# A change to a kernel

A Trainium2 kernel in raw Bass for eight cores. Each change is traced through the code before it is run; then its result is given, and at the end why.

## The inputs

From the reference program:

~~~python
D_MODEL = 1024
BATCH = 8
SEQ = 4096
DEPTH = 1
EPS = 1e-6
D_FF = 2816
CONV_CH = D_MODEL
CONV_WIDTH = 31
HEAD_DIM = 64
N_Q_HEADS = 16
N_KV_HEADS = 4
GROUP = N_Q_HEADS // N_KV_HEADS
WINDOW = 128
BLOCK = WINDOW
N_BUCKETS = 32
MAX_DISTANCE = 128
Q_W = N_Q_HEADS * HEAD_DIM
KV_W = N_KV_HEADS * HEAD_DIM
SPLITS = (2 * CONV_CH, Q_W, KV_W, KV_W, D_MODEL, D_MODEL)
IN_W = sum(SPLITS)
kernel_name = "hybrid_conformer_conv_swa_sink_macaron"
def setup_inputs(seed: int = 0) -> dict:
    key = jax.random.key(seed)
    ks = jax.random.split(key, 24)
    f32 = jnp.float32
    def w(k, shape, fan_in):
        return jax.random.normal(k, shape, f32) * (fan_in ** -0.5)
    def gain(k, n):
        return jnp.ones((n,), f32) + 0.01 * jax.random.normal(k, (n,), f32)
    return {
        "x": jax.random.normal(ks[0], (BATCH, SEQ, D_MODEL), f32),
        "ffn1_norm": gain(ks[1], D_MODEL),
        "ffn1_w_in": w(ks[2], (D_MODEL, 2 * D_FF), D_MODEL),
        "ffn1_w_out": w(ks[3], (D_FF, D_MODEL), D_FF),
        "mix_norm": gain(ks[4], D_MODEL),
        "w_in": w(ks[5], (D_MODEL, IN_W), D_MODEL),
        "conv_dw_kernel": w(ks[6], (CONV_WIDTH, CONV_CH), CONV_WIDTH),
        "conv_dw_bias": 0.01 * jax.random.normal(ks[7], (CONV_CH,), f32),
        "conv_ln_g": gain(ks[8], CONV_CH),
        "conv_ln_b": 0.01 * jax.random.normal(ks[9], (CONV_CH,), f32),
        "conv_w_proj": w(ks[10], (CONV_CH, D_MODEL), CONV_CH),
        "q_norm": gain(ks[11], HEAD_DIM),
        "k_norm": gain(ks[12], HEAD_DIM),
        "attn_sinks": jax.random.normal(ks[13], (N_Q_HEADS,), f32),
        "rel_bias": 0.1 * jax.random.normal(ks[14], (N_BUCKETS, N_Q_HEADS), f32),
        "attn_w_o": w(ks[15], (Q_W, D_MODEL), Q_W),
        "w_out": w(ks[16], (D_MODEL, D_MODEL), D_MODEL),
        "ffn2_norm": gain(ks[17], D_MODEL),
        "ffn2_w_in": w(ks[18], (D_MODEL, 2 * D_FF), D_MODEL),
        "ffn2_w_out": w(ks[19], (D_FF, D_MODEL), D_FF),
    }
~~~

## The kernel

This version passes the check below. Parts that the changes do not touch are left out, as marked.

~~~python
import math
from contextlib import ExitStack
import numpy as np
import concourse.bass as bass
import concourse.mybir as mybir
from concourse.bass_utils import run_bass_kernel_spmd
F32 = mybir.dt.float32
BF16 = mybir.dt.bfloat16
AF = mybir.ActivationFunctionType
ALU = mybir.AluOpType
S = 4096
D = 1024
DFF = 2816
FC = DFF // 128
KC = D // 128
EPS = 1e-6
CW = 31
T = 512
NT = S // T
QS = [(0, 6), (6, 12), (12, 17), (17, 22)]
NSLOT = 11
KB = 1024
FIRST = """p00 p01 t00 p02 t01 p03 t02 p10 t03 u00 p11 p12 u01 p13 t10 t11 t12 t13 u10 u11 u02 p20 u12 p21 t20 u03 p22 u13 t21 p23 u04 t22 u14
           t23 u20 p30 u05 t30 u21 p31 p32 u15 t31 u22 t32 p33 u23 u24 t33 u25 u30 u31 u32 u33 u34 u35"""
def ffn_steps(k):
    steps = []
    pend = None
    for s in range(2):
        for q, (f0, f1) in enumerate(QS):
            if k == 0 and s == 0 and q == 0:
                for w in FIRST.split():
                    i, n = int(w[1]), int(w[2])
                    steps.append(({"p": "pre", "t": "turn", "u": "up"}[w[0]], 0, 0, i, n))
                steps += [("down", 0, 0, i, 0) for i in range(4)]
                continue
            for i in range(4):
                steps += [("up", s, q, i, f) for f in range(f0, f1)]
                if pend is not None:
                    steps.append(pend)
                pend = ("down", s, q, i, 0)
    steps.append(pend)
    return steps if k else with_norms(steps)
def with_norms(steps):
    out, todo, made = [], [], []
    def spread(n):
        for _ in range(n):
            if todo:
                out.append(("sq",) + todo[0])
            if len(made) > 1 or (made and not todo):
                out.append(("nm",) + made.pop(0))
            if todo:
                made.append(todo.pop(0))
    for st in steps:
        out.append(st)
        if st[0] == "up":
            spread(2)
        elif st[0] == "down":
            todo += [(tag, s, i, tb) for tag, s, i in norms_after(*st[1:4]) for tb in range(4)]
    while todo or made:
        spread(1)
    return out
def norms_after(s, q, i):
    jobs = []
    if q == 3:
        jobs.append(("fin", s, i))
        if s == 0 and i > 0:
            jobs.append(("mk", 1, i - 1))
    if (s, q, i) == (1, 0, 0):
        jobs.append(("mk", 1, 3))
    return jobs
def conv_steps():
    def mix(one, other):
        out = []
        for n in range(max(len(one), len(other))):
            out += one[n:n + 1] + other[n:n + 1]
        return out
    def four(what, s, c):
        return [(what, s, c, i) for i in range(4)]
    seq = four("glu", 0, 0) + four("gate", 0, 0)
    for c in range(1, 8):
        seq += four("glu", 0, c) + mix(four("gate", 0, c), four("conv", 0, c - 1))
    seq += mix(four("glu", 1, 0), four("conv", 0, 7))
    seq += mix(four("gate", 1, 0), [("ln", 0, 0, 2), ("ln", 0, 2, 4)])
    seq += mix(four("glu", 1, 1), [("ln", 0, 4, 5), ("ln", 0, 5, 6)])
    seq += mix(four("gate", 1, 1), [("ln", 0, 6, 8), ("ln", 0, 8, 10)])
    seq += mix(four("glu", 1, 2), [("ln", 0, 10, 11), ("ln", 0, 11, 12)])
    seq += mix(four("gate", 1, 2), [("ln", 0, 12, 14), ("ln", 0, 14, 16)])
    convs = [("conv", 1, c, G) for c in range(8) for G in range(4)]
    ahead = [1, 1, 1, 2, 1, 2, 1, 2, 1, 2, 1, 2, 1, 1, 2, 1, 1, 2, 1, 1]
    for n in range(20):
        seq.append(("glu", 1, 3 + n // 4, n % 4))
        for _ in range(ahead[n]):
            seq.append(convs.pop(0))
    seq += mix(four("gate", 1, 3), convs)
    for k in range(4):
        seq += mix(four("gate", 1, 4 + k), [("ln", 1, 4 * k, 4 * k + 2), ("ln", 1, 4 * k + 2, 4 * k + 4)])
    return seq
def att_steps():
    fill = [
        ("o20 o21", "m00 o30 o31"),
        ("m10 q8 q0", "b8 q1 b0"),
        ("m20 q2 b1", "m01 q3 b2"),
        ("m11 v0 b3 q9", "m21 m30 b9"),
        ("m31 q4", "m40 v1 b4 m41"),
        ("m50 q5", "m51 b5 m60"),
        ("m61 q6 m70", "b6 m71 q7 v2"),
        ("v3 b7", "o00 o01 o10 o11"),
    ]
    steps = [("q", 0, 8), ("q", 0, 0), ("b", 0, 8), ("q", 0, 1), ("b", 0, 0), ("v", 0, 0), ("v", 0, 1), ("b", 0, 1), ("q", 0, 2),
             ("q", 0, 3), ("b", 0, 2), ("q", 0, 9), ("b", 0, 3), ("q", 0, 4), ("b", 0, 9), ("q", 0, 5), ("b", 0, 4), ("q", 0, 6),
             ("b", 0, 5), ("q", 0, 7), ("b", 0, 6), ("v", 0, 2), ("b", 0, 7), ("v", 0, 3)]
    last = None
    for t in range(NT):
        for k in range(8):
            steps.append(("sc", t, k))
            for part in range(2):
                for w in fill[k][part].split():
                    if w[0] in "qbv" and t + 1 < NT:
                        steps.append((w[0], t + 1, int(w[1:])))
                    back = t - 2 if w[0] == "o" and k == 0 else t - 1
                    if w[0] in "mo" and back >= 0:
                        steps.append((w[0], back, 2 * int(w[1]) + int(w[2])))
                if part == 0 and last is not None:
                    steps.append(("av",) + last)
            last = (t, k)
    steps.append(("av",) + last)
    steps += [("o", NT - 2, x) for x in range(4, 8)]
    tail_m = [("m", NT - 1, x) for x in range(16)]
    tail_o = [("o", NT - 1, x) for x in range(8)]
    return steps, tail_m, tail_o
def build():
    nc = bass.Bass("TRN2", target_bir_lowering=False, dynamic_dma_scratch_size=8192)
    es = ExitStack()
    def din(name, shape, dtype=F32):
        return nc.dram_tensor(name, shape, dtype, kind="ExternalInput").ap()
    def scr(name, shape, dtype):
        return nc.dram_tensor(name, shape, dtype).ap()
    x_d = din("x", [S, D])
    wu_d = [din("w1u", [FC, 128, 2048])]
    wd_d = [din("w1d", [FC, 128, D])]
    wu_d.append(din("w2u", [FC, 128, 2048]))
    wd_d.append(din("w2d", [FC, 128, D]))
    wb_d = din("wb", [16, 128, 2048])
    wq_d = din("wq", [6, 128, 2048])
    wm_d = din("wm", [8, 128, 2048])
# ... lines 146 to 158 left out
    out_d = nc.dram_tensor("out", [S, D], F32, kind="ExternalOutput").ap()
# ... lines 160 to 163 left out
    z_d = scr("z_s", [8, 128, 16, 256], BF16)
    cact_d = scr("cact_s", [S, D], BF16)
    sig_d = scr("sig_s", [NT, 16, 128, 512], F32)
    base = (nc.sbuf_base + 63) // 64 * 64
    def buf(name, kb, shape, dtype):
        off = base + int(kb * KB)
        n = int(np.prod(shape)) * (4 if dtype == F32 else 2)
        assert off % 64 == 0 and off + n <= nc.sbuf_usable_end, (name, off + n)
        return nc.alloc_sbuf_tensor_at(name, [128] + list(shape), dtype, offset=off)
    gA = buf("gA", 0, [D], F32)
    gB = buf("gB", 4, [D], F32)
# ... lines 175 to 193 left out
    cbias = buf("cbias", 104, [D], F32)
    so = [buf("so%d" % i, [108, 110, 112, 172, 174, 176, 178][i], [D], BF16) for i in range(7)]
    wG = [buf("wG%d" % i, 116 + 4 * i, [KC, 256], BF16) for i in range(4)]
    wS = [buf("wS%d" % i, 132 + 4 * i, [KC, 256], BF16) for i in range(3)]
    zfm = [buf("zfm%d" % i, 144 + 4 * i, [16, 128], BF16) for i in range(2)]
# ... lines 199 to 202 left out
    EB = [buf("EB%d" % i, 194 + 6 * i, [3, T], F32) for i in range(2)]
# ... lines 204 to 234 left out
    ps = es.enter_context(nc.psum_tensor("ps", [128, 8, 512], F32))
    def sem(name):
        return es.enter_context(nc.semaphore("s_" + name))
    def sems(name, n):
        return [sem("%s%d" % (name, i)) for i in range(n)]
    tp_done, upa_done, upb_done, dn_done = sem("tp"), sem("upa"), sem("upb"), sem("dn")
    glug_done, glua_done, gate_done, conv_done = sem("glug"), sem("glua"), sem("gate"), sem("conv")
    sc_done, av_done, q_done, b_done, v_done, m_done, o_done = [sem(n) for n in ("sc", "av", "q", "b", "v", "m", "op")]
    hact, silu, sqd, tanh = sem("hact"), sem("silu"), sem("sqd"), sem("tanh")
    lsilu, ebx = sem("lsilu"), sem("ebx")
    expd, qsq, rln, rsq, dln, den = [sem(n) for n in ("expd", "qsq", "rln", "rsq", "dln", "den")]
    hdve, mul, res, rsd, xnd = sem("hdve"), sem("mul"), sem("res"), sem("rsd"), sem("xnd")
    glud, cevd, std, agd, rvd, n1d, lnd, cst = [sem(n) for n in ("glud", "cevd", "std", "agd", "rvd", "n1d", "lnd", "cst")]
# ... lines 248 to 250 left out
    xo_dma, xt_dma = sems("xo", 4), sems("xt", 4)
    hB_dma, wG_dma, wS_dma, kk_dma = sems("hB", 5), sems("wG", 4), sems("wS", 3), sems("kk", 2)
    zo_dma, zi_dma, sig_dma, so_dma = sems("zo", 2), sems("zi", 4), sems("sig", 6), sems("so", 7)
# ... lines 254 to 257 left out
    F = [ffn_steps(0), ffn_steps(1)]
    UP, DN = {}, {}
    for k in range(2):
        for what, s, q, i, f in F[k]:
# ... lines 262 to 265 left out
    HIDPREV = {}
# ... lines 267 to 272 left out
    NRM = {}
# ... lines 274 to 276 left out
    for what, s, q, i, f in F[0]:
        if what == "sq":
            NRM[s, q, i, f] = len(NRM) + 1
    CONV = conv_steps()
    ACTN, TFFREE, SIG = {}, [], {}
    last_of = [None] * 6
    for what, s, c, i in CONV:
# ... lines 284 to 295 left out
    ATT, TAIL_M, TAIL_O = att_steps()
    MIX = ATT + F[1][:2] + TAIL_M + F[1][2:4] + TAIL_O + F[1][4:]
    RUN = {"sc": 0.5, "av": 1.0, "q": 1.75, "b": 0.3, "v": 0.9, "m": 1.75, "o": 1.75}
    STAY = {"sc": 2.8, "av": 4.5, "q": 7.0, "b": 1.2, "v": 1.5, "m": 1.5, "o": 1.5}
    NUM, BK, cnt, now, until = {}, {}, {}, 0.0, [0.0] * 8
    for st in MIX:
        if st[0] in ("up", "down"):
# ... lines 303 to 305 left out
        if st[0] in "mo" and st[1] == NT - 1:
# ... lines 307 to 323 left out
    def wait_all(e, some, value):
        for s_ in some:
            e.wait_ge(s_, value)
    def conv_out(e):
        for sl in range(7):
            e.wait_ge(so_dma[sl], 16 * ((6 if sl == 0 else 5 if sl < 3 else 0) + (3 if sl < 2 else 2)))
    def tensor(e):
        held = {}
        def room(b):
            if b in held:
                e.wait_ge(*held[b])
        def mm8(out, lhs, rhs, n=KC):
            for j in range(n):
                inst = e.matmul(out, lhs(j), rhs(j), start=j == 0, stop=j == n - 1)
            return inst
        def turn(i, tb):
            m = 4 * i + tb
            for q in range(2):
                b = 4 + 2 * q + tb % 2
                room(b)
                e.wait_ge(xnd, m + 1)
                for k in range(4):
                    inst = e.matmul(ps[:, b, 128 * k:128 * k + 128], xnA[m % 4][:, 512 * q + 128 * k:512 * q + 128 * k + 128], ident[:],
                                    start=True, stop=True)
                inst.then_inc(tp_done, 1)
                held[b] = ((hact, hdve)[q], m + 1)
        def ffn(k, steps):
            for what, s, q, i, f in steps:
                f0, f1 = QS[q] if what in ("up", "down") else (0, 0)
                if what == "turn":
                    turn(i, f)
                elif what == "up":
                    n, sl, h = UP[k, s, i, f], slots[k][f % NSLOT], hs[k][i]
                    if f == 0 and k == 1:
                        e.wait_ge(xt_dma[i], 64 + 16 * (s + 1))
                    elif f == 0 and s == 0:
                        e.wait_ge(hact, 4 * i + 4)
                        e.wait_ge(hdve, 4 * i + 4)
                    elif f == 0:
                        wait_all(e, xt_dma, 16 * (i + 1))
                    if i == 0:
                        e.wait_ge(wu_dma[sl], 16 * (4 * k + 2 * s + f // NSLOT + 1))
                    for b, c0, done, free in (((n - 1) % 2, 0, upa_done, silu), (2 + (n - 1) % 2, 128, upb_done, mul)):
                        room(b)
                        mm8(ps[:, b, :], lambda kc: wup[sl][:, kc, c0:c0 + 128], lambda kc: h[:, kc, :]).then_inc(done, 1)
                        held[b] = (free, n)
                elif what == "down":
                    r = HIDPREV[k, s, q, i][0]
                    hd = hidX if r < 0 else hidr[k][r]
                    e.wait_ge(mul, UP[k, s, i, f1 - 1])
                    if i == 0:
                        for f in range(f0, f1):
                            e.wait_ge(wd_dma[slots[k][f % NSLOT]], 16 * (4 * k + 2 * s + f // NSLOT + 1))
                    for tb in range(4):
                        for hf in range(2):
                            n = DN[k, s, q, i] - 7 + 2 * tb + hf
                            b = 4 + (n - 1) % 4
                            room(b)
                            mm8(ps[:, b, :], lambda j: hd[:, j, 128 * tb:128 * tb + 128],
                                lambda j: wdn[slots[k][(f0 + j) % NSLOT]][:, 512 * hf:512 * hf + 512], f1 - f0).then_inc(dn_done, 1)
                            held[b] = (res, n)
        e.wait_ge(cast_dma, 16)
        ffn(0, F[0])
        for what, s, c, i in CONV:
            g, t = 8 * s + c, 4 * s + i
            h = hB[t % 5]
            if what == "glu":
                w = wG[c % 4]
                if i == 0:
                    e.wait_ge(wG_dma[c % 4], 16 * (g // 4 + 1))
                if c == 0:
                    e.wait_ge(hB_dma[t % 5], 16 * (t // 5 + 1))
# ... lines 396 to 400 left out
                room(b)
                mm8(ps[:, b, :], lambda kc: w[:, kc, 128:256], lambda kc: h[:, kc, :]).then_inc(glua_done, 1)
                held[b] = (glud, 4 * g + i + 1)
            elif what == "gate":
# ... lines 405 to 412 left out
            elif what == "conv":
# ... lines 414 to 419 left out
                for gi in range(4):
                    for j in range(3):
                        inst = e.matmul(ps[:, b, gi * 128:gi * 128 + 128], zs[:, 4 * i + gi, 2 - j:130 - j], tp[:, gi, j, :],
                                        start=j == 0, stop=j == 2)
                inst.then_inc(conv_done, 1)
                held[b] = (cevd, n + 1)
        e.wait_ge(cst, 3)
        e.wait_ge(pcst, 3)
        for st in MIX:
# ... lines 429 to 447 left out
            elif what == "v":
                h = hMs[t == 1]
                mm8(ps[:, bk[0], 0:256], lambda kc: h[:, kc, 128 * u:128 * u + 128], lambda kc: wQ[5][:, kc, :]).then_inc(v_done, 1)
                held[bk[0]] = (vbd, n)
            elif what == "sc":
                blk, p, qn = 4 * t + u // 2, u % 2, qns[t % 2]
# ... lines 454 to 469 left out
                for j in range(4):
                    held[bk[j]] = (expd, 4 * (n - 1) + j + 1)
            elif what == "av":
                blk, p, p_ = 4 * t + u // 2, u % 2, pt[(n - 1) % 3]
# ... lines 474 to 477 left out
                def lhs(w, i, k, rr):
                    return ones[rr, :] if w else vb[rr, k, 64 * (2 * p + i):64 * (2 * p + i) + 64]
                for w in range(2):
                    for hf in range(lo, 2):
# ... lines 482 to 490 left out
                inst.then_inc(av_done, 1)
                held[bk[0]] = held[bk[1]] = (od, 2 * n)
            elif what == "m":
                fc, j = u // 2, u % 2
# ... lines 495 to 501 left out
                mm8(ps[:, bk[0], :], lambda kc: wM[fc][:, kc, c0:c0 + 128], lambda kc: src[:, kc, :]).then_inc(m_done, 1)
                held[bk[0]] = (mrg, n)
            else:
                tb, hf = u // 2, u % 2
# ... lines 506 to 509 left out
                mm8(ps[:, bk[0], :], lambda kc: mg[:, kc, 128 * tb:128 * tb + 128],
                    lambda kc: wO[kc // 2][:, kc % 2, 512 * hf:512 * hf + 512]).then_inc(o_done, 1)
                held[bk[0]] = (ores, n)
    def scalar(e):
        def square(x, junk, n):
            if n > 16:
                e.wait_ge(xnd, n - 16)
            if n > 1:
                e.wait_ge(sqd, n - 1)
            e.activation(out=junk, in_=x, func=AF.Square, scale=1.0 / 32, accum_out=ssum[:, (n - 1) % 16:(n - 1) % 16 + 1]).then_inc(sqd, 1)
        def turn(i, tb):
            e.wait_ge(tp_done, 2 * (4 * i + tb) + 1)
            e.activation(out=hs[0][i][:, 0:4, 128 * tb:128 * tb + 128], in_=ps[:, 4 + tb % 2, :].rearrange("p (k t) -> p k t", k=4),
                         func=AF.Copy).then_inc(hact, 1)
        def ffn(k, steps):
            for what, s, q, i, f in steps:
                if what == "pre":
                    e.wait_ge(x_dma[4 * i + f], 16)
                    square(xb[4 * i + f][:], junkA[:], 4 * i + f + 1)
                elif what == "turn":
                    turn(i, f)
                elif what == "up":
                    n = UP[k, s, i, f]
                    e.wait_ge(upa_done, n)
                    if k == 1 and n == UP[1, 0, 0, 0]:
                        e.wait_ge(ptd, 3 * 64)
                    if n > 4:
                        e.wait_ge(mul, n - 4)
                    e.activation(out=tfA[k][(n - 1) % 4][:], in_=ps[:, (n - 1) % 2, :], func=AF.Silu).then_inc(silu, 1)
                elif what == "sq":
                    tag, s1, i1, tb = s, q, i, f
                    if tag == "fin":
                        e.wait_ge(res, DN[k, s1, 3, i1] - 6 + 2 * tb)
                    else:
                        e.wait_ge(x_dma[4 * i1 + tb], 48)
                    square(xb[4 * i1 + tb][:], junkA[:], NRM[tag, s1, i1, tb])
        ffn(0, F[0])
        wait_all(e, xo_dma, 16 * 8)
        for what, s, c, i in CONV:
            g = 8 * s + c
            if what == "glu":
                n = ACTN["glu", 4 * g + i]
                e.wait_ge(glug_done, 4 * g + i + 1)
                if TFFREE[n]:
                    e.wait_ge(*TFFREE[n])
                e.activation(out=tfB[n % 6][:], in_=ps[:, n % 3, :], func=AF.Tanh, scale=0.5).then_inc(tanh, 1)
            elif what == "gate":
                for j in range(2):
                    n = ACTN["gate", 2 * (4 * g + i) + j]
                    e.wait_ge(gate_done, 2 * (4 * g + i) + j + 1)
                    if TFFREE[n]:
                        e.wait_ge(*TFFREE[n])
                    e.activation(out=tfB[n % 6][:], in_=ps[:, n % 3, :], func=AF.Tanh, scale=0.5).then_inc(tanh, 1)
                if (g, i) == (7, 3):
                    e.wait_ge(eb_dma, 32)
                    for j in range(2):
                        for k in range(3):
                            e.activation(out=EB[j][:, k, :], in_=EB[j][:, k, :], func=AF.Exp).then_inc(ebx, 1)
                    e.wait_ge(const_dma, 48)
                    e.activation(out=snk[:], in_=snk[:], func=AF.Exp).then_inc(ebx, 1)
            elif what == "ln":
                for r in range(c, i):
                    if s == 1 and r == 0:
                        e.wait_ge(conv_done, 64)
                    sl, use = (r % 3, r // 3) if s == 0 else (r % 7, r // 7 + (6 if r % 7 == 0 else 5 if r % 7 < 3 else 0))
                    e.wait_ge(lnd, 16 * s + r + 1)
                    if use:
                        e.wait_ge(so_dma[sl], 16 * use)
                    e.activation(out=so[sl][:], in_=y[:, r, :], func=AF.Silu).then_inc(lsilu, 1)
        for idx, st in enumerate(MIX):
            late = MIX[idx - 1] if idx else ("",)
            if late[0] == "av":
                n = NUM[late]
                d_ = tfM[(n - 1) % 4]
                e.wait_ge(dadd, 2 * n)
                e.activation(out=d_[:], in_=d_[:], func=AF.Ln).then_inc(dln, 1)
                e.wait_ge(dln, n)
                e.activation(out=d_[:], in_=d_[:], func=AF.Exp, scale=-1.0).then_inc(den, 1)
            elif late[0] == "o" and late[2] % 2:
                t, tb = late[1], late[2] // 2
                m = 4 * t + tb
                e.wait_ge(ores, NUM[late])
                if m > 1:
                    e.wait_ge(xo3_dma[m % 2], 16 * (m // 2))
                square(xM[XM[t, tb][0]][:], xnM[m % 2][:], NRM["op", t, tb])
            what, t, u = st[:3]
            if what in ("up", "down"):
                ffn(1, [st])
            elif what == "q":
                n = NUM[st]
                e.wait_ge(q_done, n)
                if n > 3:
                    e.wait_ge(b_done, n - 3)
                e.activation(out=sq[(n - 1) % 3][:], in_=ps[:, BK[st][0], :], func=AF.Square).then_inc(qsq, 1)
            elif what == "b":
                n = NUM[st]
                e.wait_ge(b_done, n)
                if n > 3:
                    e.wait_ge(qnd, n - 3)
                r_ = rs[(n - 1) % 3]
                e.activation(out=r_[:], in_=ps[:, BK[st][0], :], func=AF.Ln, bias=64 * EPS).then_inc(rln, 1)
                e.wait_ge(rln, n)
                e.activation(out=r_[:], in_=r_[:], func=AF.Exp, scale=-0.5).then_inc(rsq, 1)
            elif what == "sc":
                n, bk = NUM[st], BK[st]
# ... lines 615 to 622 left out
                for i in range(2):
                    e.activation(out=e_[:, i, 256 * lo:T], in_=ps[:, bk[i], 256 * lo:T], func=AF.Exp).then_inc(expd, 1)
                for i in range(2):
                    e.activation(out=e_[mp, 2, 256 * i:256 * i + 256], in_=ps[mp, bk[2 + i], 0:256], func=AF.Exp).then_inc(expd, 1)
    def vector(e):
        def normed(x, gain, out, n):
            e.wait_ge(rsd, n)
            c = slice((n - 1) % 16, (n - 1) % 16 + 1)
            e.scalar_tensor_tensor(out=out, in0=x, scalar=rstd[:, c], in1=gain, op0=ALU.mult, op1=ALU.mult).then_inc(xnd, 1)
        def turn(i, tb):
            e.wait_ge(tp_done, 2 * (4 * i + tb) + 2)
            e.tensor_copy(out=hs[0][i][:, 4:8, 128 * tb:128 * tb + 128],
                          in_=ps[:, 6 + tb % 2, :].rearrange("p (k t) -> p k t", k=4)).then_inc(hdve, 1)
        def ffn(k, steps):
            for what, s, q, i, f in steps:
                f0, f1 = QS[q] if what in ("up", "down") else (0, 0)
                if what == "pre":
                    m = 4 * i + f
                    if m > 3:
                        e.wait_ge(tp_done, 2 * (m - 3))
                    normed(xb[m][:], gA[:], xnA[m % 4][:], m + 1)
                elif what == "turn":
                    turn(i, f)
                elif what == "up":
                    n = UP[k, s, i, f]
                    r, freed = HIDPREV[k, s, q, i]
                    hd = hidX if r < 0 else hidr[k][r]
                    e.wait_ge(upb_done, n)
                    e.wait_ge(silu, n)
                    if f == f0 and freed:
                        e.wait_ge(dn_done, freed)
                    e.tensor_tensor(out=hd[:, f - f0, :], in0=ps[:, 2 + (n - 1) % 2, :], in1=tfA[k][(n - 1) % 4][:], op=ALU.mult).then_inc(mul, 1)
                elif what == "down":
                    for tb in range(4):
                        xt = xb[4 * i + tb]
                        if q == 0:
                            e.wait_ge(x_dma[4 * i + tb], 16 + 32 * s + 64 * k)
                        for hf in range(2):
                            n = DN[k, s, q, i] - 7 + 2 * tb + hf
                            e.wait_ge(dn_done, n)
                            if q:
                                e.wait_ge(res, DN[k, s, q - 1, i] - 7 + 2 * tb + hf)
                            xv = xt[:, 512 * hf:512 * hf + 512]
                            e.scalar_tensor_tensor(out=xv, in0=ps[:, 4 + (n - 1) % 4, :], scalar=0.5, in1=xv, op0=ALU.mult, op1=ALU.add).then_inc(res, 1)
                elif what == "nm" and s == "fin":
                    tag, s1, i1, tb = s, q, i, f
                    m = 16 * s1 + 4 * i1 + tb
                    if m > 3:
                        e.wait_ge(xo_dma[m % 4], 16 * (m // 4))
                    if m == 0:
                        e.wait_ge(const_dma, 48)
                    e.wait_ge(res, DN[k, s1, 3, i1] - 6 + 2 * tb)
                    normed(xb[4 * i1 + tb][:], gB[:], xnA[m % 4][:], NRM[tag, s1, i1, tb])
                elif what == "nm":
                    tag, s1, i1, tb = s, q, i, f
                    m = 4 * i1 + tb
                    if m > 3:
                        e.wait_ge(xt_dma[m % 4], 16 * (m // 4))
                    normed(xb[m][:], gA[:], xnH[m % 4][:], NRM[tag, s1, i1, tb])
# ... lines 682 to 689 left out
        def stats(s, r, j):
            e.wait_ge(cevd, 32 * s + 16 + 16 * j)
            if j == 0 and s == 1:
                e.wait_ge(agd, r + 1)
            e.bn_stats(out=bst[r][:, 6 * j:6 * j + 6], in_=y[:, r, 512 * j:512 * j + 512]).then_inc(std, 1)
        n_ln = 0
        for what, s, c, i in CONV:
            g = 8 * s + c
            if what == "glu":
# ... lines 699 to 701 left out
                e.wait_ge(tanh, n + 1)
                e.wait_ge(glua_done, 4 * g + i + 1)
                e.scalar_tensor_tensor(out=zf[:, :, 32 * i:32 * i + 32], in0=tfB[n % 6][:].rearrange("p (m r) -> p r m", r=16), scalar=1.0,
                                       in1=ps[:, 3 + i % 2, :].rearrange("p (m r) -> p r m", r=16), op0=ALU.add, op1=ALU.mult).then_inc(glud, 1)
            elif what == "conv":
# ... lines 707 to 712 left out
                if n == 32:
                    e.wait_ge(lsilu, 16)
                e.wait_ge(conv_done, n + 1)
                e.tensor_tensor(out=y[:, :, ch:ch + 32].rearrange("p r (g c) -> p g r c", g=4),
                                in0=ps[:, 5 + n % 3, :].rearrange("p (g r c) -> p g r c", g=4, r=16),
# ... lines 718 to 722 left out
            elif what == "ln":
# ... lines 724 to 736 left out
                for q, r in enumerate(rows):
                    e.wait_ge(n1d, 16 * s + r + 1)
                    e.scalar_tensor_tensor(out=y[:, r, :], in0=y[:, r, :], scalar=rv[:, q:q + 1], in1=lnb[:],
                                           op0=ALU.mult, op1=ALU.add).then_inc(lnd, 1)
        e.wait_ge(ebx, 7)
        for idx, st in enumerate(MIX):
# ... lines 743 to 789 left out
            elif what == "o":
                n, (kx, use), hf = NUM[st], XM[t, u // 2], u % 2
                e.wait_ge(o_done, n)
                if hf == 0:
                    e.wait_ge(xM_dma[kx], 16 * (2 * use + 1))
                xv = xM[kx][:, 512 * hf:512 * hf + 512]
                e.scalar_tensor_tensor(out=xv, in0=ps[:, BK[st][0], :], scalar=0.5, in1=xv, op0=ALU.mult, op1=ALU.add).then_inc(ores, 1)
    def gpsimd(e):
        def load_up(k, s, f):
            sl = slots[k][f % NSLOT]
            e.dma_start(out=wup[sl][:], in_=wu_d[k][f].rearrange("p (k n) -> p k n", n=256)).then_inc(wu_dma[sl], 16)
        def load_dn(k, s, f):
            sl = slots[k][f % NSLOT]
            e.dma_start(out=wdn[sl][:], in_=wd_d[k][f]).then_inc(wd_dma[sl], 16)
        def rsqrt(n):
            e.wait_ge(sqd, n)
            c = slice((n - 1) % 16, (n - 1) % 16 + 1)
            e.tensor_scalar(out=ssum[:, c], in0=ssum[:, c], scalar1=EPS, scalar2=None, op0=ALU.add).then_inc(epd, 1)
            e.wait_ge(epd, n)
            e.tensor_tensor(out=rstd[:, c], in0=ssum[:, c], in1=mh[:, 0:1], op=ALU.pow).then_inc(rsd, 1)
        def after(s, f):
            return (s, f + NSLOT) if f < NSLOT else (s + 1, f - NSLOT)
        def ffn(k, steps):
            for what, s, q, i, f in steps:
                if what == "sq":
                    rsqrt(NRM[s, q, i, f])
                    continue
                f0, f1 = QS[q] if what == "down" else (0, 0)
                if what == "up" and i == 3 and after(s, f)[0] < 2 and (s, q) != (0, 3):
                    e.wait_ge(upb_done, UP[k, s, i, f])
                    load_up(k, *after(s, f))
                elif what == "down":
                    if i == 3 and after(s, f0)[0] < 2 and (s, q) != (0, 3):
                        e.wait_ge(dn_done, DN[k, s, q, i])
                        for f in range(f0, f1):
                            if after(s, f)[0] < 2:
                                load_dn(k, *after(s, f))
                    if (s, q, i) == (1, 0, 1):
                        wait_all(e, xt_dma, 64 if k == 0 else 96)
                        for f in range(QS[3][0], QS[3][1]):
                            load_up(k, 1, f - NSLOT)
                            load_dn(k, 1, f - NSLOT)
# ... lines 832 to 850 left out
        for f in range(6, 10):
            load_up(0, 0, f)
            load_dn(0, 0, f)
        e.wait_ge(dn_done, DN[0, 0, 0, 0])
        load_up(0, 0, 10)
        load_dn(0, 0, 10)
        for f in range(11, 17):
            load_up(0, 0, f)
        e.dma_start(out=cmask[:], in_=cmask_d).then_inc(cast_dma, 16)
        e.wait_ge(dn_done, DN[0, 0, 0, 3])
        for f in range(11, 17):
            load_dn(0, 0, f)
        rest = F[0].index(("up", 0, 1, 0, 6))
        cut = F[0].index(("down", 1, 2, 3, 0)) + 1
        ffn(0, F[0][rest:cut])
        def load_pair(dst, src, done):
            e.dma_start(out=dst, in_=src.rearrange("p (k n) -> p k n", n=256)).then_inc(done, 16)
        e.wait_ge(dn_done, DN[0, 1, 2, 3])
        for k in range(2):
            load_pair(wG[k][:], wb_d[k], wG_dma[k])
            load_pair(wS[k][:], wb_d[8 + k], wS_dma[k])
        ffn(0, F[0][cut:])
        e.wait_ge(dn_done, DN[0, 1, 3, 3])
        e.dma_start(out=kk[0][:], in_=kk_d[0]).then_inc(kk_dma[0], 16)
        for b in zsh:
            e.memset(b[:, :, 0:2], 0.0).then_inc(pcst, 1)
        e.wait_ge(cast_dma, 32)
        n_ln = 0
        for what, s, c, i in CONV:
            g = 8 * s + c
            if what == "glu" and i == 0 and g + 2 < 16:
                if g > 1:
                    e.wait_ge(glua_done, 4 * (g - 1))
                if g == 0:
                    e.wait_ge(hB_dma[4], 16)
                if g == 8:
                    wait_all(e, hB_dma[:3], 32)
                load_pair(wG[(g + 2) % 4][:], wb_d[(g + 2) % 8], wG_dma[(g + 2) % 4])
            elif what == "gate" and i == 0 and g + 2 < 16:
                if g > 0:
                    e.wait_ge(gate_done, 8 * g)
                load_pair(wS[(g + 2) % 3][:], wb_d[8 + (g + 2) % 8], wS_dma[(g + 2) % 3])
            elif what == "conv":
                if i == 0 and g < 15:
                    if g:
                        e.wait_ge(toepd, 4 * g)
                    e.dma_start(out=kk[(g + 1) % 2][:], in_=kk_d[(g + 1) % 8]).then_inc(kk_dma[(g + 1) % 2], 16)
                if i == 0:
                    e.wait_ge(kk_dma[g % 2], 16 * (g // 2 + 1))
                n = 4 * g + i
                if n > 2:
                    e.wait_ge(conv_done, n - 2)
                e.tensor_tensor(out=toep[n % 3][:].rearrange("p g b (r c) -> p (g b r) c", c=8),
                                in0=kk[g % 2][:, 192 * i:192 * i + 192].rearrange("p (a o) -> p a o", o=1).to_broadcast([128, 192, 8]),
                                in1=cmask[:].rearrange("p (o c) -> p o c", o=1).to_broadcast([128, 192, 8]), op=ALU.mult).then_inc(toepd, 1)
            elif what == "ln":
                nr = i - c
                mv, rv = bmv[n_ln % 2], brs[n_ln % 2]
                n_ln += 1
                e.wait_ge(agd, 16 * s + i)
                e.tensor_scalar(out=rv[:, 0:nr], in0=mv[:, 0:nr, 1], scalar1=4 * EPS, scalar2=None, op0=ALU.add).then_inc(vpd, 1)
                e.wait_ge(vpd, n_ln)
                e.tensor_tensor(out=rv[:, 0:nr], in0=rv[:, 0:nr], in1=mh[:, 0:nr], op=ALU.pow).then_inc(rvd, 1)
                if (s, c) == (1, 0):
                    e.wait_ge(glua_done, 64)
                    wait_all(e, zo_dma, 16 * 8)
                    for j in range(6):
                        load_pair(wQ[j][:], wq_d[j], wQ_dma)
        e.wait_ge(hM_dma[0], 16)
        e.wait_ge(ebx, 7)
        for j in range(8):
            e.wait_ge(lsilu, 16 + j + 1)
            load_pair(wM[j][:], wm_d[j], wM_dma)
        e.wait_ge(cact_dma[0], 16)
        for j in range(4):
            e.dma_start(out=wO[j][:], in_=wo_d[j].rearrange("p (k n) -> p k n", n=D)).then_inc(wO_dma, 16)
        conv_out(e)
        for idx, st in enumerate(MIX[:len(ATT) + 4 + 16 + 8 + 2]):
            late = MIX[idx - 1] if idx else ("",)
            if late[0] == "m" and late[2] % 2:
                t, fc = late[1], late[2] // 2
                X = 16 * t + 2 * fc
# ... lines 933 to 947 left out
            if late[0] == "o" and late[2] % 2:
                rsqrt(NRM["op", late[1], late[2] // 2])
            what, t, u = st[:3]
            if what == "sc":
# ... lines 952 to 973 left out
    def sync(e):
        def row(dst, src, done):
            e.dma_start(out=dst, in_=src.partition_broadcast(128)).then_inc(done, 16)
        def load_x(src, s, i):
            for tb in range(4):
                r0, b = (4 * s + i) * T + tb * 128, 4 * i + tb
                e.dma_start(out=xb[b][:], in_=src[r0:r0 + 128, :]).then_inc(x_dma[b], 16)
                if src is x_d and (s, i, tb) == (0, 0, 0):
                    row(gA[:], g1_d, gain_dma)
        def load_turned(dst, src, t, done):
            e.dma_start_transpose(out=dst, in_=src[t * T:(t + 1) * T, :]).then_inc(done, 16)
# ... lines 985 to 994 left out
        def hB_ready(t):
            wait_all(e, xo_dma, 16 * (t + 1))
        for what, s, q, i, f in F[0]:
            if what != "down":
                continue
            for tag, s1, i1 in norms_after(s, q, i):
                if tag == "fin":
                    for tb in range(4):
                        r0, b = (4 * s + i) * T + tb * 128, 4 * i + tb
                        e.wait_ge(res, DN[0, s, q, i] - 6 + 2 * tb)
                        e.dma_start(out=x1_d[r0:r0 + 128, :], in_=xb[b][:]).then_inc(x_dma[b], 16)
                        if tb:
                            e.wait_ge(xnd, NRM["fin", s, i, tb - 1])
                            m = 16 * s + 4 * i + tb - 1
                            e.dma_start(out=xn2_d[r0 - 128:r0, :], in_=xnA[m % 4][:]).then_inc(xo_dma[m % 4], 16)
                    e.wait_ge(xnd, NRM["fin", s, i, 3])
                    m = 16 * s + 4 * i + 3
                    e.dma_start(out=xn2_d[r0:r0 + 128, :], in_=xnA[m % 4][:]).then_inc(xo_dma[m % 4], 16)
                    if s == 0:
                        for tb in range(4):
                            e.wait_ge(x_dma[4 * i + tb], 32)
                            r0 = (4 + i) * T + tb * 128
                            e.dma_start(out=xb[4 * i + tb][:], in_=x_d[r0:r0 + 128, :]).then_inc(x_dma[4 * i + tb], 16)
                    elif i == 0:
                        hB_ready(1)
                        e.wait_ge(upb_done, UP[0, 1, 0, 21])
                        load_turned(hB[1][:], xn2_d, 1, hB_dma[1])
                    elif i < 3:
                        hB_ready(i + 1)
                        e.wait_ge(upb_done, UP[0, 1, i, 21])
                        load_turned(hB[i + 1][:], xn2_d, i + 1, hB_dma[i + 1])
                else:
                    for tb in range(4):
                        m = 4 * i1 + tb
                        e.wait_ge(xnd, NRM["mk", 1, i1, tb])
                        if tb == 0:
                            e.wait_ge(upb_done, UP[0, 0, i1, 21])
                        e.dma_start_transpose(out=hs[0][i1][:, :, 128 * tb:128 * tb + 128], in_=xnH[m % 4][:]).then_inc(xt_dma[m % 4], 16)
            if (s, q, i) == (1, 2, 0):
                wait_all(e, xt_dma, 64)
                hB_ready(0)
                load_turned(hB[0][:], xn2_d, 0, hB_dma[0])
        e.wait_ge(dn_done, DN[0, 1, 3, 3])
        row(cbias[:], cb_d, ln_dma)
        row(lnb[:], lnb_d, ln_dma)
        e.wait_ge(mul, UP[0, 1, 3, 21])
        row(lng[:], lng_d, ln_dma)
        hB_ready(4)
        load_turned(hB[4][:], xn2_d, 4, hB_dma[4])
        todo = []
        def load_z():
            s, c = todo.pop()
            n = 8 * s + c
            zs, zr = zsh[c % 4], z_d[c].rearrange("(g c) r m -> (c r) g m", c=8)
            e.wait_ge(zo_dma[c % 2], 16 * (n // 2 + 1))
            if n > 3:
                e.wait_ge(conv_done, 4 * (n - 3))
            if s == 0:
                e.wait_ge(pcst, 7)
                e.dma_start(out=zs[:, :, 2:130], in_=zr[:, :, 0:128]).then_inc(zi_dma[c % 4], 16)
            else:
                e.dma_start(out=zs[:], in_=zr[:, :, 126:256]).then_inc(zi_dma[c % 4], 16)
        for what, s, c, i in CONV:
            g, t = 8 * s + c, 4 * s + i
            if what == "glu" and i == 3:
                e.wait_ge(glud, 4 * g + 4)
                e.dma_start(out=z_d[c, :, :, 128 * s:128 * s + 128], in_=zfm[c % 2][:]).then_inc(zo_dma[c % 2], 16)
                todo.append((s, c))
            elif what == "glu" and i == 1 and todo:
                load_z()
            elif what == "gate":
                for j in range(2):
                    n = ACTN["gate", 2 * (4 * g + i) + j]
                    e.wait_ge(tanh, n + 1)
                    e.dma_start(out=sig_d[t, 2 * c + j], in_=tfB[n % 6][:]).then_inc(sig_dma[n % 6], 16)
                if i == 1 and todo:
                    load_z()
                if g == 7 and i < 3:
                    e.wait_ge(gate_done, 2 * (4 * g + i) + 2)
                    hB_ready(5 + i)
                    load_turned(hB[i][:], xn2_d, 5 + i, hB_dma[i])
                if i == 3 and (s, c) in ((0, 3), (0, 5)):
                    j = (c - 3) // 2
                    e.dma_start(out=EB[j][:], in_=eb_d[:, j * 1536:(j + 1) * 1536].rearrange("p (a n) -> p a n", n=T)).then_inc(eb_dma, 16)
                if (s, c, i) == (1, 6, 0):
                    e.wait_ge(wQ_dma, 16 * 6)
                    load_turned(hMs[0][:], xn2_d, 0, hM_dma[0])
            elif what == "ln":
                for r in range(c, i):
                    sl = r % 3 if s == 0 else r % 7
                    e.wait_ge(lsilu, 16 * s + r + 1)
                    e.dma_start(out=cact_d.rearrange("(s m r) d -> s r m d", s=2, r=16)[s, r], in_=so[sl][:]).then_inc(so_dma[sl], 16)
        def cact_load(t):
            conv_out(e)
            load_turned(cacts[t == NT - 1][:], cact_d, t, cact_dma[t == NT - 1])
        def sg_load(X):
            t, u = X // 16, X % 16
            if X > 5:
                e.wait_ge(mgd, (X - 6) // 2 + 1)
            k_, stored = SIG["tile", t, u]
            e.wait_ge(sig_dma[k_], stored)
            e.dma_start(out=sg[X % 6][:], in_=sig_d[t, u]).then_inc(sg_dma[X % 6], 16)
        def x1_load(t, tb):
            kx, use = XM[t, tb]
            if use:
                e.wait_ge(xM_dma[kx], 32 * use)
            r0 = t * T + 128 * tb
            e.wait_ge(x_dma[(4 * t + tb) % 16], 32 if t < 4 else 64)
            e.dma_start(out=xM[kx][:], in_=x1_d[r0:r0 + 128, :]).then_inc(xM_dma[kx], 16)
        def x2_store(t, tb):
            kx, use = XM[t, tb]
            r0 = t * T + 128 * tb
            e.wait_ge(ores, 8 * t + 2 * tb + 2)
            e.dma_start(out=x2_d[r0:r0 + 128, :], in_=xM[kx][:]).then_inc(xM_dma[kx], 16)
        def xn3_store(t, tb):
            m = 4 * t + tb
            e.wait_ge(xnd, NRM["op", t, tb])
            e.dma_start(out=xn3_d[128 * m:128 * m + 128, :], in_=xnM[m % 2][:]).then_inc(xo3_dma[m % 2], 16)
        def projected(t):
            e.wait_ge(q_done, NUM["q", t, 7])
            e.wait_ge(v_done, NUM["v", t, 3])
        def h3_load(s, i):
            t = 4 * s + i
            wait_all(e, xo3_dma, 16 * 2 * (t + 1))
            load_turned(hs[1][i][:], xn3_d, t, xt_dma[i])
        e.wait_ge(lsilu, 32)
        e.wait_ge(wM_dma, 16 * 8)
        load_turned(hMs[1][:], xn2_d, 1, hM_dma[1])
# ... lines 1123 to 1179 left out
        for i in range(4):
            for tb in range(4):
                kx, use = XM[i, tb]
                e.wait_ge(xM_dma[kx], 32 * (use + 1))
            load_x(x2_d, 0, i)
        for what, s, q, i, f in F[1]:
            if what != "down" or q != 3:
                continue
            for tb in range(4):
                r0, b = (4 * s + i) * T + tb * 128, 4 * i + tb
                if (s, i, tb) == (1, 3, 3):
                    for hf in range(2):
                        c = slice(512 * hf, 512 * hf + 512)
                        e.wait_ge(res, DN[1, s, q, i] - 1 + hf)
                        e.dma_start(out=out_d[r0:r0 + 128, c], in_=xb[b][:, c]).then_inc(x_dma[12 + hf], 16)
                    continue
                e.wait_ge(res, DN[1, s, q, i] - 6 + 2 * tb)
                e.dma_start(out=out_d[r0:r0 + 128, :], in_=xb[b][:]).then_inc(x_dma[b], 16)
            if s == 0:
                if i == 0:
# ... lines 1200 to 1202 left out
                for tb in range(4):
                    e.wait_ge(x_dma[4 * i + tb], 96)
                    r0 = (4 + i) * T + tb * 128
                    e.dma_start(out=xb[4 * i + tb][:], in_=x2_d[r0:r0 + 128, :]).then_inc(x_dma[4 * i + tb], 16)
        for b in range(16):
            e.wait_ge(x_dma[b], 144 if b in (12, 13) else 112 if b == 15 else 128)
# ... lines 1209 to 1216 left out
def bucket_of(d):
    if d < 16:
        return d
    val = np.log(np.float32(d) / np.float32(16)) / np.float32(math.log(128 / 16)) * np.float32(16)
    return min(16 + int(np.float32(val)), 31)
def lay_out(inp):
    a = {k: np.asarray(v, dtype=np.float32) for k, v in inp.items() if k != "x"}
    def pairs(w1, w2):
        n = w1.shape[1] // 128
        r = lambda w: w.reshape(KC, 128, n, 128).transpose(2, 1, 0, 3)
        return np.ascontiguousarray(np.concatenate([r(w1), r(w2)], axis=3).reshape(n, 128, 2048))
# ... lines 1228 to 1266 left out
    return {
# ... lines 1268 to 1280 left out
        "qkg": np.ascontiguousarray(np.stack([np.tile(a["q_norm"], 2), np.tile(a["k_norm"], 2)], axis=1)),
# ... lines 1282 to 1284 left out
_NC_CACHE = {}
def kernel(**inputs):
    ncores = 8
    if "nc" not in _NC_CACHE:
        _NC_CACHE["nc"] = build()
    nc = _NC_CACHE["nc"]
    x = np.ascontiguousarray(np.asarray(inputs["x"], dtype=np.float32))
    shared = lay_out(inputs)
    in_maps = [dict(shared, x=x[b]) for b in range(ncores)]
    res = run_bass_kernel_spmd(nc, in_maps, core_ids=list(range(ncores)))
    return np.stack([np.asarray(r["out"], dtype=np.float32) for r in res.results], axis=0)
~~~

## The check

Each version is built for the chip and then run in the instruction-level simulator with its race detector on. The run must end, and the outputs must be finite and agree with the reference within bounds. A version can fail by a data race, a semaphore race, a deadlock, NaN or inf, wrong values, a read of memory that it has not written, or a refusal by the build. The simulator fills memory that was never written with NaN and refuses most reads of bytes that still belong to an earlier tile.

## Change 1, to the kernel above

~~~diff
--- before.py
+++ after.py
@@ -84,17 +84,24 @@
     seq += mix(four("glu", 1, 1), [("ln", 0, 4, 5), ("ln", 0, 5, 6)])
     seq += mix(four("gate", 1, 1), [("ln", 0, 6, 8), ("ln", 0, 8, 10)])
     seq += mix(four("glu", 1, 2), [("ln", 0, 10, 11), ("ln", 0, 11, 12)])
-    seq += mix(four("gate", 1, 2), [("ln", 0, 12, 14), ("ln", 0, 14, 16)])
+    seq += mix(four("glu", 1, 3), [("ln", 0, 12, 14), ("ln", 0, 14, 16)])
+    tiles = four("glu", 1, 4) + four("glu", 1, 5) + four("glu", 1, 6) + four("glu", 1, 7) + four("gate", 1, 2) + four("gate", 1, 3)
     convs = [("conv", 1, c, G) for c in range(8) for G in range(4)]
-    ahead = [1, 1, 1, 2, 1, 2, 1, 2, 1, 2, 1, 2, 1, 1, 2, 1, 1, 2, 1, 1]
-    for n in range(20):
-        seq.append(("glu", 1, 3 + n // 4, n % 4))
-        for _ in range(ahead[n]):
+    for n in range(24):
+        seq.append(tiles[n])
+        for _ in range(1 if n % 3 < 2 else 2):
             seq.append(convs.pop(0))
-    seq += mix(four("gate", 1, 3), convs)
     for k in range(4):
         seq += mix(four("gate", 1, 4 + k), [("ln", 1, 4 * k, 4 * k + 2), ("ln", 1, 4 * k + 2, 4 * k + 4)])
-    return seq
+    steps, held = [], []
+    for st in seq:
+        steps.append(st)
+        if st[0] == "ln":
+            held.append(("out",) + st[1:])
+        elif st[0] in ("glu", "gate"):
+            steps += held
+            held = []
+    return steps + held
 def att_steps():
     fill = [
         ("o20 o21", "m00 o30 o31"),
@@ -544,7 +551,16 @@
                         e.wait_ge(x_dma[4 * i1 + tb], 48)
                     square(xb[4 * i1 + tb][:], junkA[:], NRM[tag, s1, i1, tb])
         ffn(0, F[0])
-        wait_all(e, xo_dma, 16 * 8)
+        def ln_out(s, r0, r1):
+            for r in range(r0, r1):
+                if s == 1 and r == 0:
+                    e.wait_ge(conv_done, 64)
+                sl, use = (r % 3, r // 3) if s == 0 else (r % 7, r // 7 + (6 if r % 7 == 0 else 5 if r % 7 < 3 else 0))
+                e.wait_ge(lnd, 16 * s + r + 1)
+                if use:
+                    e.wait_ge(so_dma[sl], 16 * use)
+                e.activation(out=so[sl][:], in_=y[:, r, :], func=AF.Silu).then_inc(lsilu, 1)
+        e.wait_ge(xnd, NRM["mk", 1, 3, 3])
         for what, s, c, i in CONV:
             g = 8 * s + c
             if what == "glu":
@@ -552,6 +568,8 @@
                 e.wait_ge(glug_done, 4 * g + i + 1)
                 if TFFREE[n]:
                     e.wait_ge(*TFFREE[n])
+                elif n > 1:
+                    e.wait_ge(xo_dma[n - 2], 16 * 8)
                 e.activation(out=tfB[n % 6][:], in_=ps[:, n % 3, :], func=AF.Tanh, scale=0.5).then_inc(tanh, 1)
             elif what == "gate":
                 for j in range(2):
@@ -559,6 +577,8 @@
                     e.wait_ge(gate_done, 2 * (4 * g + i) + j + 1)
                     if TFFREE[n]:
                         e.wait_ge(*TFFREE[n])
+                    elif n > 1:
+                        e.wait_ge(xo_dma[n - 2], 16 * 8)
                     e.activation(out=tfB[n % 6][:], in_=ps[:, n % 3, :], func=AF.Tanh, scale=0.5).then_inc(tanh, 1)
                 if (g, i) == (7, 3):
                     e.wait_ge(eb_dma, 32)
@@ -567,15 +587,8 @@
                             e.activation(out=EB[j][:, k, :], in_=EB[j][:, k, :], func=AF.Exp).then_inc(ebx, 1)
                     e.wait_ge(const_dma, 48)
                     e.activation(out=snk[:], in_=snk[:], func=AF.Exp).then_inc(ebx, 1)
-            elif what == "ln":
-                for r in range(c, i):
-                    if s == 1 and r == 0:
-                        e.wait_ge(conv_done, 64)
-                    sl, use = (r % 3, r // 3) if s == 0 else (r % 7, r // 7 + (6 if r % 7 == 0 else 5 if r % 7 < 3 else 0))
-                    e.wait_ge(lnd, 16 * s + r + 1)
-                    if use:
-                        e.wait_ge(so_dma[sl], 16 * use)
-                    e.activation(out=so[sl][:], in_=y[:, r, :], func=AF.Silu).then_inc(lsilu, 1)
+            elif what == "out":
+                ln_out(s, c, i)
         for idx, st in enumerate(MIX):
             late = MIX[idx - 1] if idx else ("",)
             if late[0] == "av":
@@ -878,15 +891,17 @@
         n_ln = 0
         for what, s, c, i in CONV:
             g = 8 * s + c
-            if what == "glu" and i == 0 and g + 2 < 16:
+            if what == "glu" and i == 0 and g + 2 < 16 and g != 8:
                 if g > 1:
                     e.wait_ge(glua_done, 4 * (g - 1))
                 if g == 0:
                     e.wait_ge(hB_dma[4], 16)
+                load_pair(wG[(g + 2) % 4][:], wb_d[(g + 2) % 8], wG_dma[(g + 2) % 4])
+            elif what == "gate" and i == 0 and g + 2 < 16:
                 if g == 8:
                     wait_all(e, hB_dma[:3], 32)
-                load_pair(wG[(g + 2) % 4][:], wb_d[(g + 2) % 8], wG_dma[(g + 2) % 4])
-            elif what == "gate" and i == 0 and g + 2 < 16:
+                    e.wait_ge(glua_done, 28)
+                    load_pair(wG[2][:], wb_d[2], wG_dma[2])
                 if g > 0:
                     e.wait_ge(gate_done, 8 * g)
                 load_pair(wS[(g + 2) % 3][:], wb_d[8 + (g + 2) % 8], wS_dma[(g + 2) % 3])
@@ -1042,8 +1057,13 @@
         hB_ready(4)
         load_turned(hB[4][:], xn2_d, 4, hB_dma[4])
         todo = []
+        def ln_store(s, r0, r1):
+            for r in range(r0, r1):
+                sl = r % 3 if s == 0 else r % 7
+                e.wait_ge(lsilu, 16 * s + r + 1)
+                e.dma_start(out=cact_d.rearrange("(s m r) d -> s r m d", s=2, r=16)[s, r], in_=so[sl][:]).then_inc(so_dma[sl], 16)
         def load_z():
-            s, c = todo.pop()
+            s, c = todo.pop(0)
             n = 8 * s + c
             zs, zr = zsh[c % 4], z_d[c].rearrange("(g c) r m -> (c r) g m", c=8)
             e.wait_ge(zo_dma[c % 2], 16 * (n // 2 + 1))
@@ -1079,11 +1099,8 @@
                 if (s, c, i) == (1, 6, 0):
                     e.wait_ge(wQ_dma, 16 * 6)
                     load_turned(hMs[0][:], xn2_d, 0, hM_dma[0])
-            elif what == "ln":
-                for r in range(c, i):
-                    sl = r % 3 if s == 0 else r % 7
-                    e.wait_ge(lsilu, 16 * s + r + 1)
-                    e.dma_start(out=cact_d.rearrange("(s m r) d -> s r m d", s=2, r=16)[s, r], in_=so[sl][:]).then_inc(so_dma[sl], 16)
+            elif what == "out":
+                ln_store(s, c, i)
         def cact_load(t):
             conv_out(e)
             load_turned(cacts[t == NT - 1][:], cact_d, t, cact_dma[t == NT - 1])
~~~

### Trace

1. The diff, hunk by hunk.
   - `conv_steps`: the second-half order becomes glu(1,3) mixed with the last two ln steps, then 24 `tiles` (glu 4 to 7, gate 2, gate 3) carrying 32 convs, then gates 4 to 7. New `("out", s, r0, r1)` steps follow the next glu or gate after each ln.
   - `scalar`, before CONV: the wait for all `xo_dma` at 128 is replaced by `xnd >= NRM["mk",1,3,3]`.
   - `scalar` glu and gate: where `TFFREE[n]` is empty and n > 1, a wait on `xo_dma[n - 2]`.
   - `scalar` ln: the Silu into `so` moves to the "out" step.
   - `gpsimd`: the wG[2] load for g = 8 moves from glu(1,0,0) to gate(1,0,0).
   - `sync`: `ln_store` at "out"; `todo.pop(0)` in place of `pop()`.

2. The form of the list. "out" is `("out",) + st[1:]`, a 4-tuple, so every `for what, s, c, i in CONV` unpacks. The printed branches of vector, gpsimd and tensor name their steps and skip "out". The build loop that fills ACTN, TFFREE and SIG is mostly left out; it already met "conv" and "ln", which carry no tile. The counts: 24 tiles in groups of 1, 1, 2 pop 32 convs, exactly the list. Each glu and gate of s = 1 appears once: glu 0 to 2, then 3, then 4 to 7; gate 0, 1, then 2, 3, then 4 to 7. Gates and glus still ascend in g, which every counter assumes.

3. Does `held` lose a step? The last ln is (1,14,16), after gate(1,7,1); gate(1,7,2) follows and flushes it. The last ln of s = 0 comes after glu(1,3,1); its out follows glu(1,3,2). All 32 rows get a Silu and a store in ascending r.

4. z loads on sync. `load_z` runs at glu i = 1 or gate i = 1. Cumulative convs after tile n (from 0): n=2 gives 4, n=5 gives 8, n=11 gives 16.
   - (1,0) loads at gate(1,0,1) and (1,1) at gate(1,1,1).
   - (1,2) loads at glu(1,3,1): zo_dma[0] >= 96, conv_done >= 28.
   - (1,3) loads at glu(1,4,1), n=1: conv_done >= 32, all first-half convs.
   - (1,4) loads at glu(1,5,1), n=5: conv_done >= 36, conv(1,0,3), popped at n=2.
   - (1,5) loads at n=9: needs 40, popped at n=5. (1,6) at n=13: needs 44, popped at n=8.
   - (1,7) loads at gate(1,2,1), n=17: needs 48, popped at n=11.
   
   Is each load before its use? conv(1,4,0) is the 17th conv, at n=12; (1,5,0) the 21st, at n=15; (1,6,0) the 25th, at n=18; (1,7,0) the 29th, at n=21. Loads come at 5, 9, 13 and 17. At most one entry sits in `todo`, so `pop(0)` and `pop()` agree. No cycle there.

5. Could a zo_dma wait be met by a later store? Store (1,4) shares zo_dma[0] with (1,2), and sync issues it at glu(1,4,3), after load_z(1,2) has waited for 96. The same spacing holds to the end: load (1,5) at glu(1,6,1) precedes store (1,7). Vector's zfm reuse wait lies partly in left-out lines; sync issues each store two glu groups ahead of the reuse.

6. wG. For g = 8, at gate(1,0,0): `e.wait_ge(glua_done, 28)` covers g = 0 to 6, and g = 6 was the last user of wG[2]. The consumer glu(1,2,0) waits `wG_dma[2] >= 16 * (10 // 4 + 1)` = 48; loads at g = 0, 4 and 8 give 48. g = 12 waits wG[0] at 64: the initial load plus g = 2, 6, 10. g = 14 waits wG[2] at 64: g = 0, 4, 8, 12. g = 15 waits wG[3] at 64: g = 1, 5, 9, 13. Refills wait `4 * (g - 1)`, so g = 12 waits 44 (g = 10 finished, the user of wG[2]). The moved `hB_dma[:3] >= 32` wait is met by transposes that sync issues at gate(0,7,0..2), before anything that depends on this gpsimd step.

7. wS. gate(1,2,0) waits gate_done 80 and refills wS[0] for g = 12; g = 9, the last user of wS[0], is done at 80. gate(1,2) uses wS[1], loaded at gate(1,0,0). Gate order is unchanged, so the counts hold with the gates later.

8. The late Silu and y. The first second-half conv is after glu(1,4,0); vector waits `lsilu >= 16` at n = 32. On scalar the last s = 0 out precedes glu(1,3,3), so it stands before anything that waits on that conv. Its `lnd` is made by vector's ln steps, also earlier. For s = 1 the first out follows gate(1,4,1); its conv_done 64 comes after all convs were popped by tile 23. Slot uses for `so` keep r order on scalar and sync, and `e.wait_ge(so_dma[sl], 16 * use)` went along with the move.

9. Does sync stall in front of a store that scalar needs? Sync meets out after the same glu or gate as scalar; at a gate it waits for tanh, which scalar issues before the Silu. A tanh reusing a slot waits on sig_dma stores sync issued at earlier steps, or on vector's glud of an earlier glu. Both queues follow one list, so no cycle forms. gate(1,6,0) waits wQ_dma 96; gpsimd issues those at ln(1,0,2), after all glu steps and zo stores. That also holds.

10. Scalar's weakened start. TFFREE is empty only for the first use of the six slots (`last_of = [None] * 6`), so n = 2..5 index xo_dma[0..3], in range; n = 0..3 are glu(0,0,0..3), and 4 and 5 are gate(0,0,0). If tfB[2..5] lie over xnA[0..3], each wait, at 16 * 8, covers eight stores of that xnA buffer, its last reader. n = 0 and 1 have only the xnd wait. Question: what do tfB[0] and tfB[1] lie over? The declaration is left out. Two [512] fp32 tiles are 4 KiB, the size of gA at offset 0, and gA's last reader is `normed(xb[m][:], gA[:], xnH[m % 4][:], ...)` for mk(1,3,3), which is what the new xnd value marks. gB would need the last fin norm instead. The printed lines fit the gA reading but do not prove it.

11. Does anyone lean on tanh as proof that xo is done? Vector's first zf write waits tanh and glua_done; glua_done follows all FFN matmuls on TensorE, which the Trainium skill's TensorE page has completing in program order. zfm lies at 144 KiB, in the region of wG and wS, which are loaded without any xo wait. The other scalar writes (`so`, EB, snk) come after n = 5, so all four xo waits have passed.

12. Forecast: no cycle and no count mismatch is found; a race is possible only through the unprinted place of tfB[0..1]. The riskiest new access is the first tanh into tfB[0], closed by `e.wait_ge(xnd, NRM["mk", 1, 3, 3])` if it overlays gA. A pass is expected; a data race there is the next most likely outcome.

Verdict before the run: it passes the check (chance of passing: 85 in 100).

### Result

The version passed the check.

## Why change 1 passed

A near version failed with a data race:

~~~text
RaceCondition: Single-core race (core 0)
WRITE(tfB4_147) without proper synchronization with prior op READ(xnA2_94) that updates s_xo2 to 128, but this WRITE only waited on s_xo2 >= 112. The prior op is SDMA packets on HWDGE queue of SP (qSPDynamicHW) engines 0,1,2,3,4,5,6,7,8,9,10,11,12,13,14,15 (#118 on engine 0).
Prior Instruction I-28923 :  SP DMACopy out=[dt.bfloat16@xn2_set+3932160:[[1024, 128], [1, 1024]]] in=[dt.bfloat16@xnA2_94_set:[[1024, 128], [1, 1024]]] queue=qSPDynamicHW mode=Copy oob_is_err=True cce_op=AluOpType.bypass single_packet=False ant_dge_precooked=True  update:S[s_xo2]+=16
[cut]
~~~

From that version to this one (the hunks that bear on the fault; 6 others are left out):

~~~diff
--- before.py
+++ after.py
@@ -562,4 +578,6 @@
                     if TFFREE[n]:
                         e.wait_ge(*TFFREE[n])
+                    elif n > 1:
+                        e.wait_ge(xo_dma[n - 2], 16 * 8)
                     e.activation(out=tfB[n % 6][:], in_=ps[:, n % 3, :], func=AF.Tanh, scale=0.5).then_inc(tanh, 1)
                 if (g, i) == (7, 3):
~~~

The easiest place to break is the first trip through the six `tfB` slots, where `TFFREE[n]` is empty. The old `wait_all(e, xo_dma, 16 * 8)` covered all of it. Now `e.wait_ge(xnd, NRM["mk", 1, 3, 3])` covers norms that have run, not the last DMA stores that read `xnA`.

CONV begins with four glu tiles, then gate(0,0,0) with two, so n = 4 and 5 are gate tiles. This version guards them with `elif n > 1: e.wait_ge(xo_dma[n - 2], 16 * 8)`. For n = 4 that is `xo_dma[2]` at 128, the last of eight stores of `xnA[2]` (32 stores over four buffers).

The near version has the guard in the glu branch only. Its message shows the result: the write of `tfB4` knew `s_xo2 >= 112`, while the read of `xnA2` raises it to 128. The 112 likely came through vector's `e.wait_ge(xo_dma[m % 4], 16 * (m // 4))` at m = 30, 16 * 7, which orders all stores but the last. n = 5 against `xo_dma[3]` likely had the same gap (not run).

The deciding rule comes from the message: the write must be ordered after the completion of the DMA that reads the bytes; here the guard waits for the count that the reading DMA itself brings. The Trainium skill's DMA page agrees that only the full increment means a DMA is finished.

The reordered list holds too: each z load precedes its conv, and the wG and wS counts match.

On a chip. No chip run of this version is shown, and a pass in the simulator leaves that open.

The trace in hindsight. The forecast was right. Step 10 decided it: it puts n = 4 and 5 in gate(0,0,0) and has each wait at 128 cover eight stores.

Recounts agree: conv 17 falls at tile 12, `wG_dma[2]` reaches 48 before glu(1,2,0), and `gate_done` 80 covers g = 9.

Step 10 guessed two overlays. The message confirms `tfB4` over `xnA2`, which supports `tfB[2..5]` over `xnA[0..3]`. The gA reading for `tfB[0]` and `tfB[1]` is still unprinted; the pass says only that no race was reported there. Step 12 named `tfB[0]` as the riskiest write, whereas the near version failed at `tfB4`. Step 9's account of slot frees rested on left-out TFFREE lines.

To carry over. When one wait for all stores is split into waits per slot at each slot's first reuse, list which branch makes each first use and check that every such branch carries the wait, at the count the last store brings.
